# A change to a kernel

A Trainium2 kernel in Tile for eight cores. Each change is traced through the code before it is run; then its result is given, and at the end why.

## The inputs

From the reference program:

~~~python
D_MODEL = 1024
BATCH = 1
SEQ = 512
DEPTH = 2
CHUNK = 64
N_B_LAYERS = DEPTH // 2
N_A_LAYERS = DEPTH - N_B_LAYERS
SSM_EXPAND = 2
SSM_D_INNER = SSM_EXPAND * D_MODEL
SSM_HEAD_DIM = 64
SSM_HEADS = SSM_D_INNER // SSM_HEAD_DIM
SSM_GROUPS = 8
SSM_HEADS_PER_GROUP = SSM_HEADS // SSM_GROUPS
SSM_STATE = 128
SSM_CONV = 4
SSM_CONV_DIM = SSM_D_INNER + 2 * SSM_GROUPS * SSM_STATE
SSM_IN_DIM = 2 * SSM_D_INNER + 2 * SSM_GROUPS * SSM_STATE + SSM_HEADS
SSD_CHUNK = CHUNK
DT_MIN = 0.001
DT_MAX = 0.1
DIFF_HEAD_DIM = 64
DIFF_V_DIM = 2 * DIFF_HEAD_DIM
DIFF_HEADS = D_MODEL // DIFF_V_DIM
DIFF_WIDTH = DIFF_HEADS * DIFF_V_DIM
KV_DIM = DIFF_HEADS * 2 * DIFF_HEAD_DIM + DIFF_WIDTH
Q_BLOCK = 128
ALIBI_MAX_EXP = 8.0
EPS = 1e-5
kernel_name = "yoco_mamba2_diffattn_alibi_trunk"
_drawn_inputs = setup_float32
def setup_float32(seed: int = 0) -> dict:
    key = jax.random.key(0)
    ks = jax.random.split(key, 18)
    f32 = jnp.float32
    def nrm(k, shape, scale):
        return jax.random.normal(k, shape, f32) * scale
    def gain(k, shape):
        return 1.0 + 0.05 * jax.random.normal(k, shape, f32)
    x = jax.random.normal(ks[0], (BATCH, SEQ, D_MODEL), f32)
    a_norm_g = gain(ks[1], (N_A_LAYERS, D_MODEL))
    a_w_in = nrm(ks[2], (N_A_LAYERS, D_MODEL, SSM_IN_DIM), D_MODEL ** -0.5)
    a_conv_w = nrm(ks[3], (N_A_LAYERS, SSM_CONV, SSM_CONV_DIM), SSM_CONV ** -0.5)
    a_conv_b = nrm(ks[4], (N_A_LAYERS, SSM_CONV_DIM), 0.01)
    u = jax.random.uniform(ks[5], (N_A_LAYERS, SSM_HEADS), f32)
    dt0 = jnp.exp(u * (math.log(DT_MAX) - math.log(DT_MIN)) + math.log(DT_MIN))
    a_dt_bias = dt0 + jnp.log(-jnp.expm1(-dt0))
    a_a_log = jnp.log(jax.random.uniform(ks[6], (N_A_LAYERS, SSM_HEADS), f32, 1.0, 16.0))
    a_d_skip = gain(ks[7], (N_A_LAYERS, SSM_HEADS))
    a_gate_norm_g = gain(ks[8], (N_A_LAYERS, SSM_D_INNER))
    a_w_out = nrm(ks[9], (N_A_LAYERS, SSM_D_INNER, D_MODEL), SSM_D_INNER ** -0.5)
    kv_norm_g = gain(ks[10], (D_MODEL,))
    w_kv = nrm(ks[11], (D_MODEL, KV_DIM), D_MODEL ** -0.5)
    b_norm_g = gain(ks[12], (N_B_LAYERS, D_MODEL))
    b_w_in = nrm(ks[13], (N_B_LAYERS, D_MODEL, 2 * DIFF_WIDTH), D_MODEL ** -0.5)
    b_lambda = nrm(ks[14], (N_B_LAYERS, 4, DIFF_HEAD_DIM), 0.1)
    b_sub_g = gain(ks[15], (N_B_LAYERS, DIFF_V_DIM))
    b_w_out = nrm(ks[16], (N_B_LAYERS, DIFF_WIDTH, D_MODEL), DIFF_WIDTH ** -0.5)
    final_norm_g = gain(ks[17], (D_MODEL,))
    return {"x": x, "a_norm_g": a_norm_g, "a_w_in": a_w_in, "a_conv_w": a_conv_w,
            "a_conv_b": a_conv_b, "a_dt_bias": a_dt_bias, "a_a_log": a_a_log,
            "a_d_skip": a_d_skip, "a_gate_norm_g": a_gate_norm_g, "a_w_out": a_w_out,
            "kv_norm_g": kv_norm_g, "w_kv": w_kv, "b_norm_g": b_norm_g, "b_w_in": b_w_in,
            "b_lambda": b_lambda, "b_sub_g": b_sub_g, "b_w_out": b_w_out,
            "final_norm_g": final_norm_g}
def setup_float32(seed=0):
    import zlib
    import numpy as np
    out = dict(_drawn_inputs(seed))
    spreads = {}
    factors = {'a_conv_b': 5.005, 'kv_norm_g': 3.068, 'b_norm_g': 3.04, 'b_sub_g': 4.391}
    for name, (base, spread) in spreads.items():
        noise = np.random.default_rng([zlib.crc32(name.encode()), seed]).standard_normal(out[name].shape)
        drawn = base * np.exp(spread * noise) if base else spread * noise
        out[name] = __import__('jax').numpy.asarray(drawn.astype(out[name].dtype))
    for name, factor in factors.items():
        out[name] = (out[name] * factor).astype(out[name].dtype)
    return out
def setup_inputs():
    return {k: jnp.asarray(v).astype(jnp.bfloat16) for k, v in setup_float32(0).items()}
~~~

## The kernel

This version passes the check below. Parts that the changes do not touch are left out, as marked.

~~~python
import contextlib
import math
from concourse import mybir
import concourse.bass as bass
BF = mybir.dt.bfloat16
F32 = mybir.dt.float32
HF = mybir.dt.float16
ALU = mybir.AluOpType
AF = mybir.ActivationFunctionType
AX = mybir.AxisListType
GROUPS = [list(range(8))]
EPS = 1e-5
NP = 4
# ... lines 14 to 23 left out
        "a_d_skip": (None, eight),
    }
ET = mybir.EngineType
U16 = mybir.dt.uint16
def kernel(tc, ins, outs):
    nc = tc.nc
    out = outs[0][0]
    with tc.sbuf_pool(name="c", bufs=1) as cp, tc.sbuf_pool(name="w", bufs=2) as wp, \
# ... lines 32 to 38 stand in the diff
LAT = {"PE": dict(PE=0.0, DVE=.2, ACT=.2, POOL=.2), "ACT": dict(PE=.18, DVE=.05, ACT=.14, POOL=.14),
       "DVE": dict(PE=.15, DVE=.12, ACT=.13, POOL=.16, NET=1.1), "POOL": dict(PE=.12, DVE=.07, ACT=.1, POOL=.1)}
COL = .0656 / 128
class Plan:
    def __init__(self, nbanks):
        self.ops, self.writers, self.avail, self.nbanks = [], {}, {}, nbanks
    def op(self, alts, r, w, al=None, extra=0.0):
        if isinstance(alts, tuple):
            alts = [alts]
        deps = set()
        for k in list(r) + list(w):
            deps.update(self.writers.get(k, ()))
        for k in r:
            assert k in self.writers or k in self.avail, k
        o = dict(alts=alts, deps=sorted(deps), r=r, w=w, al=al, extra=extra, i=len(self.ops),
                 ready=max([self.avail.get(k, 0.0) for k in r] + [0.0]))
        self.ops.append(o)
        for k in w:
            self.writers.setdefault(k, []).append(o["i"])
        return o["i"]
    def lat(self, a, ea, eb):
        return self.ops[a]["extra"] + LAT.get(ea, {}).get(eb, 0.0)
    def schedule(self, free, prio=None, force=None):
        ops = self.ops
        succ = [[] for _ in ops]
        for o in ops:
            for d in o["deps"]:
                succ[d].append(o["i"])
        tail = [0.0] * len(ops)
        for o in reversed(ops):
            e, du, _ = o["alts"][0]
# ... lines 70 to 72 left out
        owner = {o["al"]: None for o in ops if o["al"]}
# ... lines 74 to 77 left out
        while left:
            cand = []
            for i in left:
# ... lines 81 to 83 left out
                if o["al"] and owner[o["al"]] is None and all(b is None for b in banks):
                    continue
                best = None
                for e, du, fn in (o["alts"] if not force or force[i] < 0 else o["alts"][force[i]:force[i] + 1]):
                    t = max([free[e], o["ready"]] + [done[d][0] + self.lat(d, done[d][1], e) for d in o["deps"]])
                    if o["al"] and owner[o["al"]] is None:
# ... lines 90 to 92 left out
                cand.append((best[1], best, i))
            assert cand, "no bank left"
            _, b0, _ = min(cand, key=lambda c: (c[0], c[2]))
            conf = [c for c in cand if c[1][2] == b0[2] and c[1][0] < b0[1] - 1e-9]
            _, (t, f, e, fn), i = max(conf, key=lambda c: (tail[c[2]], -c[2]))
            o = ops[i]
            bank = None
            if o["al"] and owner[o["al"]] is None:
                bank = min((b, n) for n, b in enumerate(banks) if b is not None)[1]
                owner[o["al"]] = bank
# ... lines 103 to 109 left out
            res.append((t, f, e, fn, i))
        self.owner = owner
        return sorted(res, key=lambda c: (c[0], c[4]))
def body(tc, nc, ins, out, cp, wp, pp):
    V, S, G, T = nc.vector, nc.scalar, nc.gpsimd, nc.tensor
    def const(shape, dt, name):
        return cp.tile(shape, dt, name=name)
# ... lines 117 to 120 left out
    S.preload_act_table_set("natural_log_exp_and_others")
    pid = nc.sync.partition_id()
    pida = nc.scalar.partition_id()
    pidv = nc.vector.partition_id()
    x = ins["x"][0]
    win = ins["a_w_in"][0].rearrange("(k p) c -> p k c", p=128)
    wx = const([128, 8, 256], BF, "wx")
    wb = const([128, 8, 128], BF, "wb")
    wc = const([128, 8, 128], BF, "wc")
    wz = const([128, 8, 256], BF, "wz")
    wdt = const([128, 8, 4], BF, "wdt")
    rows0 = const([8, 128], BF, "rows0")
# ... lines 133 to 138 stand in the diff
    xcol = const([128, 4, 128], BF, "xcol")
    wo = const([128, 16, 128], BF, "wo")
    w40 = const([128, 8, 4, 128], BF, "w40")
    w4 = const([128, 8, 4, 128], HF, "w4")
    wob = const([128, 8, 128], BF, "wob")
    lam4 = const([128, 4, 64], BF, "lam4")
    fg = const([128, 128], BF, "fg")
    subg = const([128, 128], BF, "subg")
    ld = nc.sync.dma_start
    la = nc.scalar.dma_start
    lg = nc.gpsimd.dma_start
# ... lines 150 to 160 stand in the diff
    ld(out=wdt[:], in_=win[:, :, bass.ds(pid * 4 + 6144, 4)])
# ... lines 162 to 167 stand in the diff
    ld(out=rows2[10:18, :], in_=ins["b_norm_g"][0].rearrange("(k p) -> k p", p=128))
    ld(out=xcol[:], in_=x.rearrange("(q p) c -> p q c", p=128)[:, :, bass.ds(pid * 128, 128)])
    ld(out=wo[:], in_=ins["a_w_out"][0].rearrange("(k p) c -> p k c", p=128))
    wkv = ins["w_kv"][:, :].rearrange("(k p) c -> p k c", p=128)
    wqg = ins["b_w_in"][0].rearrange("(k p) c -> p k c", p=128)
    ld(out=w40[:, :, 0, :], in_=wqg[:, :, bass.ds(pid * 128, 128)])
    ld(out=w40[:, :, 1, :], in_=wqg[:, :, bass.ds(pid * 128 + 1024, 128)])
    ld(out=w40[:, :, 2, :], in_=wkv[:, :, bass.ds(pid * 128, 128)])
    ld(out=w40[:, :, 3, :], in_=wkv[:, :, bass.ds(pid * 128 + 1024, 128)])
    ld(out=lam4[:], in_=ins["b_lambda"][0].partition_broadcast(128))
    ld(out=subg[:], in_=ins["b_sub_g"][0].partition_broadcast(128))
    ld(out=wob[:], in_=ins["b_w_out"][0].rearrange("(k p) c -> p k c", p=128))
    ld(out=fg[:], in_=ins["final_norm_g"][:].partition_broadcast(128))
# ... lines 181 to 193 left out
    P = Plan(7)
    P.avail.update(AVAIL)
    st = {}
    def bk(n, dt=F32):
        b = bankt[P.owner[n]]
        return b[:] if dt == F32 else b[:].bitcast(dt)
    def pe(n, cols):
        return n * max(.03, cols * COL)
    cc = None
    with contextlib.ExitStack() as stack, tc.manual_schedule(engines={ET.PE, ET.DVE, ET.Activation, ET.Pool}):
        def ag(dst, src, i, dur):
            kd = f"E{i}"
            def send():
                inc = cc.remote_dma_broadcast_einops(dst[:], src[:], remote_sem=cc.sems[i], repeat="R p f -> S p R f")
                cc.wait_inc(cc.sems[i], inc, acquire=[dst[:]])
            P.op(("POOL", .06, send), [f"pay{i}"], [f"trig{i}"], extra=.45)
            P.op(("NET", dur, None), [f"trig{i}"], [kd], extra=1.0)
        ones_bf = const([128, 512], BF, "ones_bf")
        ident = const([128, 128], HF, "ident")
        identb = const([128, 128], BF, "identb")
        tri_le = const([128, 128], HF, "tri_le")
# ... lines 215 to 222 stand in the diff
        asel(ident[:], ob, 1, -1, ALU.is_equal, "ones", "ident")
        asel(identb[:], ob, 1, -1, ALU.is_equal, "ones", "identb")
        for k, t, src in (("alog", alog, "a_a_log"), ("dtb", dtb, "a_dt_bias"), ("dsk", dsk, "a_d_skip")):
            P.op(("POOL", .53, lambda t=t, src=src: lg(out=t[:], in_=ins[src][0].partition_broadcast(128))), ["ident"], [k], extra=2.6)
        asel(tri_le[:], ob, -1, 1, ALU.is_ge, "ones", "tri_le")
        asel(tri_gt[:], ob, 1, -1, ALU.is_gt, "ones", "tri_gt")
        alibi = const([128, 512], F32, "alibi")
        slt = const([128, 8], F32, "slt")
        nslope = const([128, 1], F32, "nslope")
        P.op(("POOL", .5, lambda: G.iota(alibi[:], pattern=[[1, 512]], base=-384, channel_multiplier=-1,
                                         allow_small_or_imprecise_dtypes=True)), [], ["iota"])
        def slopes():
# ... lines 235 to 241 stand in the diff
            V.memset(alibi[0:64, 448:512], 1e9)
        P.op(("DVE", .6, al2), ["al1", "nslope"], ["alibi"])
        uT = const([128, 4, 515], HF, "uT")
        P.op(("DVE", .02, lambda: V.memset(uT[:, :, 0:3], 0.0)), [], ["uT0"])
        def rstd(ss, key, name, scale, eps=EPS):
            ms, r = const([128, 1], F32, "ms" + name), const([128, 1], F32, "rs" + name)
            P.op([("DVE", .07, lambda: V.tensor_scalar(ms[:], ss, scale, eps, ALU.mult, ALU.add)),
                  ("POOL", .15, lambda: G.tensor_scalar(ms[:], ss, scale, eps, ALU.mult, ALU.add))], [key], ["ms" + name])
            P.op(("POOL", .51, lambda: G.tensor_tensor(r[:], ms[:], negh[:], ALU.pow)), ["ms" + name, "negh"], ["rs" + name])
# ... lines 251 to 253 left out
        def rstd8(e, key, ms, name):
            r = const([128, 1], F32, "rs" + name)
            P.op(("DVE", .09, lambda: V.scalar_tensor_tensor(j8[:], e.bitcast(F32), 1.0 / 1024, eps8[:], ALU.mult, ALU.add,
                                                             accum_out=ms[:])), [key, "eps8"], ["ms" + name])
            P.op(("POOL", .51, lambda: G.tensor_tensor(r[:], ms[:], negh[:], ALU.pow)), ["ms" + name, "negh"], ["rs" + name])
            return r
        def scalemul(o, i, sc, n):
            return [("DVE", n[0], lambda: V.tensor_scalar(o, i, sc, None, ALU.mult)),
                    ("ACT", n[1], lambda: S.activation(o, i, AF.Copy, scale=sc))]
        def copy(o, i, nd, na, first="ACT"):
            a = [("ACT", na, lambda: S.copy(o, i)), ("DVE", nd, lambda: V.tensor_copy(o, i))]
            return a if first == "ACT" else a[::-1]
        cols1 = const([128, 28], F32, "cols1")
        diagw = const([128, 16, 128], HF, "diagw")
        hT = [const([128, 8, 256], HF, f"hT{a}") for a in range(2)]
        def hs(p, k):
            return hT[p // 2][:, k, 128 * (p % 2):128 * (p % 2) + 128]
# ... lines 271 to 277 stand in the diff
        rb = [const([128, 256], F32, f"rbx{a}") for a in range(2)]
        def norm(a):
            xa = xT[a]
            for i in range(2):
                o_, i_ = sqT[a][:, 4 * i:4 * i + 4, :], xa[:, 4 * i:4 * i + 4, :]
                P.op([("DVE", .56, lambda o_=o_, i_=i_: V.tensor_tensor(o_, i_, i_, ALU.mult)),
                      ("ACT", .95, lambda o_=o_, i_=i_: S.activation(o_, i_, AF.Square))], [f"xT{a}"], [f"sq{a}"])
            for i in range(4):
                def hd(i=i):
                    for k in (2 * i, 2 * i + 1):
                        V.tensor_scalar(hT[a][:, k, :], xa[:, k, :], cols1[:, k:k + 1], None, ALU.mult)
                def ha(i=i):
                    for k in (2 * i, 2 * i + 1):
                        S.activation(hT[a][:, k, :], xa[:, k, :], AF.Copy, scale=cols1[:, k:k + 1])
                def hp(i=i):
                    G.tensor_tensor(hT[a][:, 2 * i:2 * i + 2, :], xa[:, 2 * i:2 * i + 2, :],
                                    cols1[:, 2 * i:2 * i + 2].unsqueeze(2).to_broadcast([128, 2, 256]), ALU.mult)
                P.op([("DVE", .4, hd), ("ACT", .72, ha), ("POOL", 1.0, hp)], [f"xT{a}", "cols0"], [f"h{a}p{i // 2}"])
            n, bn = f"ssx{a}", f"bcx{a}"
            def ssm():
                for q in range(2):
                    for k in range(8):
                        T.matmul(bk(n)[:, q:q + 1], sqT[a][:, k, 128 * q:128 * q + 128], ones_bf[:, 0:1], start=(k == 0), stop=(k == 7))
            P.op(("PE", pe(16, 1), ssm), [f"sq{a}", "ones"], [n], al=n)
            ms = const([128, 2], F32, f"msx{a}")
            r_ = rs4[:, 2 * a:2 * a + 2]
            P.op(("DVE", .07, lambda: V.tensor_scalar(ms[:], bk(n)[:, 0:2], 1.0 / 1024, EPS, ALU.mult, ALU.add)), [n], [f"msx{a}"])
            P.op(("POOL", .67, lambda: G.tensor_tensor(r_, ms[:], negh[:].to_broadcast([128, 2]), ALU.pow)), [f"msx{a}", "negh"], [f"rs{a}"])
            P.op([("POOL", .15, lambda: G.tensor_scalar(rsh4[:, 2 * a:2 * a + 2], r_, 0.5, 0.0, ALU.mult, ALU.add)),
                  ("DVE", .07, lambda: V.tensor_scalar(rsh4[:, 2 * a:2 * a + 2], r_, 0.5, None, ALU.mult))], [f"rs{a}"], [f"rsh{a}x"])
# ... lines 308 to 312 left out
            P.op(("PE", pe(1, 256), lambda: T.matmul(bk(bn)[:, 0:256], ob, dr[:], start=True, stop=True)), [f"dr{a}", "ones"], [bn], al=bn)
            P.op([("ACT", .26, lambda: S.copy(rb[a][:], bk(bn)[:, 0:256])), ("DVE", .33, lambda: V.tensor_copy(rb[a][:], bk(bn)[:, 0:256]))],
                 [bn], [f"rb{a}x"])
        for a in range(2):
            norm(a)
        for b in range(4):
            def dwp(b=b):
                G.tensor_tensor(diagw[:, 4 * b:4 * b + 4, :], ident[:].unsqueeze(1).to_broadcast([128, 4, 128]),
                                cols1[:, 8 + 4 * b:12 + 4 * b].unsqueeze(2).to_broadcast([128, 4, 128]), ALU.mult)
            def dwd(b=b):
                for k in range(4):
                    V.tensor_scalar(diagw[:, 4 * b + k, :], ident[:], cols1[:, 8 + 4 * b + k:9 + 4 * b + k], None, ALU.mult)
            def dwa(b=b):
                for k in range(4):
                    S.activation(diagw[:, 4 * b + k, :], ident[:], AF.Copy, scale=cols1[:, 8 + 4 * b + k:9 + 4 * b + k])
            P.op([("POOL", 1.0, dwp), ("DVE", .65, dwd), ("ACT", 1.17, dwa)], ["cols1", "ident"], [f"diagw{b}"])
        nega = const([128, 4], F32, "nega")
        P.op(("ACT", .1, lambda: S.activation(nega[:], alog[:], AF.Exp)), ["alog"], ["nega"])
# ... lines 331 to 339 left out
        W = [wx[:, :, 0:128], wx[:, :, 128:256], wb, wc]
        xb = [const([128, 4, 256], HF, f"xb{a}") for a in range(2)]
        def uproj(a, g):
            n = f"u{a}{g}"
            for j in range(2):
                def mm(j=j):
                    for i in range(2):
                        for k in range(4 * j, 4 * j + 4):
                            T.matmul(bk(n)[:, 256 * i:256 * i + 256], W[2 * g + i][:, k, :], hT[a][:, k, :], start=(j == 0 and i == 0 and k == 0),
                                     stop=(k == 7), skip_group_check=True)
# ... lines 350 to 356 stand in the diff
                for i in range(2):
# ... lines 358 to 368 stand in the diff
        dtv, av, lnv, dt, adtf, adtr = (const(f16_, F32, n) for n in ("dtv", "av", "lnv", "dt", "adtf", "adtr"))
        adt = const(f16_, HF, "adt")
        e8 = const([128, 2, 4, 4], F32, "e8")
        R = [const([128, 4, 128], HF, f"R{p}") for p in range(NP)]
        def dtmm():
            for p in range(NP):
                for k in range(8):
                    T.matmul(bk("dp")[:, 4 * p:4 * p + 4], hs(p, k), wdt[:, k, :], start=(k == 0), stop=(k == 7))
        P.op(("PE", .85, dtmm), ["h0p0", "h0p1", "h1p0", "h1p1", "wdt"], ["dp"], al="dp")
        P.op(("DVE", .09, lambda: V.tensor_tensor(dtv[:], bk("dp")[:, 0:16].rearrange("p (a b) -> p a b", a=4),
                                                  rs4[:].unsqueeze(2).to_broadcast(f16_), ALU.mult)), ["dp", "rs0", "rs1"], ["dtv0"])
        P.op(("DVE", .09, lambda: V.tensor_tensor(dtv[:], dtv[:], dtb[:].unsqueeze(1).to_broadcast(f16_), ALU.add)), ["dtv0", "dtb"], ["dtv"])
        P.op(("DVE", .09, lambda: V.scalar_tensor_tensor(av[:], dtv[:], -1.0, dtv[:], ALU.mult, ALU.max)), ["dtv"], ["av"])
        def lns():
# ... lines 383 to 388 stand in the diff
        P.op(("DVE", .08, lambda: V.tensor_copy(adt[:], adtf[:])), ["adtf"], ["adt"])
        P.op(("DVE", .08, lambda: V.tensor_copy(adtr[:], adt[:])), ["adt"], ["adtr"])
        def cums():
            adt2 = adt[:].rearrange("p a b -> p (a b)")
# ... lines 393 to 399 stand in the diff
                                adtr[:, p, :].unsqueeze(2).to_broadcast([128, 4, 128]), ALU.mult)
            def rd():
                for hh in range(4):
                    V.tensor_scalar(R[p][:, hh, :], tri_le[:], adtr[:, p, hh:hh + 1], None, ALU.mult)
            def ra():
                for hh in range(4):
                    S.activation(R[p][:, hh, :], tri_le[:], AF.Copy, scale=adtr[:, p, hh:hh + 1])
            P.op([("POOL", 1.0, rp), ("DVE", .65, rd), ("ACT", 1.17, ra)], ["adtr", "tri_le"], [f"R{p}"])
        for a in range(2):
            for g in range(2):
                uproj(a, g)
        for p in range(NP):
            mkR(p)
        decs = [const([128, 4, 128], HF, f"dec{p}") for p in range(NP)]
        def seg(p, tab):
            sg, dec = f"seg{p}", decs[p]
            P.op(("PE", pe(1, 512), lambda: T.matmul(bk(sg), tri_gt[:], R[p][:].rearrange("p a b -> p (a b)"), start=True, stop=True)),
# ... lines 417 to 427 stand in the diff
            def zp():
                for k in range(8):
                    T.matmul(bk(zn)[:, 0:256], hs(p, k), wz[:, k, :], start=(k == 0), stop=(k == 7))
            P.op(("PE", pe(8, 256), zp), [f"h{a}p0", f"h{a}p1", "wz"], [zn], al=zn)
            P.op(("ACT", .28, lambda: S.activation(sz[p][:], bk(zn)[:, 0:256], AF.Silu, scale=rs4[:, p:p + 1])), [zn, "T1", f"rs{a}"], [f"sz{p}"])
            silus.append(f"sz{p}")
        for p in range(NP):
            zproj(p)
        P.op(("ACT", 1.28, lambda: S.preload_act_table_set("exp_and_others")), silus, ["exptab"])
        for p in range(NEARLY, NP):
            seg(p, "exptab")
        cols2 = const([128, 18], F32, "cols2")
        P.op(("PE", .07, lambda: T.transpose(bk("tpc", BF)[:, 0:18], rows2[:], identb[0:18, 0:18])), ["rows2", "identb"], ["tpc"], al="tpc")
        P.op(("DVE", .08, lambda: V.tensor_copy(cols2[:], bk("tpc", BF)[:, 0:18])), ["tpc"], ["cols2"])
# ... lines 442 to 444 left out
        def ssd(p):
            a = p // 2
            def xbp(b):
                return xb[a][:, b, 128 * (p % 2):128 * (p % 2) + 128]
            dec, M = decs[p], const([128, 4, 128], HF, f"M{p}")
            xdt, cbm = const([128, 4, 64], HF, f"xdt{p}"), const([128, 128], HF, f"cbm{p}")
            tr, cbn, yn_, yopn, stn, zn, tyn = (f"{n}{p}" for n in ("tr", "cbp", "y", "yop", "st", "z", "ty"))
            x0, x1 = f"xb{a}0", f"xb{a}1"
            def trx():
                for b in range(2):
                    T.transpose(bk(tr, HF)[:, b * 128:(b + 1) * 128], xbp(b), ident[:])
            P.op(("PE", pe(2, 128), trx), [x0, "ident"], [tr], al=tr)
            P.op(("DVE", .34, lambda: V.tensor_tensor(xdt[:], v4(bk(tr, HF)[:, 0:256]),
                                                      dt[:, p, :].unsqueeze(2).to_broadcast([128, 4, 64]), ALU.mult)),
                 [tr, "dt"], [f"xdt{p}"])
            def cbt():
                T.matmul(bk(cbn)[:, 0:128], xbp(2), xbp(3), start=True, stop=True)
                if p < NP - 1:
                    T.transpose(bk(cbn, HF)[:, 256:384], xbp(2), ident[:])
            P.op(("PE", pe(2, 128), cbt), [x1, "ident"], [cbn], al=cbn)
            P.op(("DVE", .2, lambda: V.tensor_tensor(cbm[:], bk(cbn)[:, 0:128], tri_le[:], ALU.mult)), [cbn, "tri_le"], [f"cbm{p}"])
            P.op(("DVE", .34, lambda: V.tensor_tensor(M[:], dec[:], cbm[:].unsqueeze(1).to_broadcast([128, 4, 128]), ALU.mult)),
                 [f"cbm{p}", f"dec{p}"], [f"M{p}"])
            if p < NP - 1:
                btok, x2 = const([128, 128], HF, f"btok{p}"), const([128, 4, 64], HF, f"x2_{p}")
                P.op([("ACT", .16, lambda: S.copy(btok[:], bk(cbn, HF)[:, 256:384])),
                      ("DVE", .13, lambda: V.tensor_copy(btok[:], bk(cbn, HF)[:, 256:384]))], [cbn], [f"btok{p}"])
                P.op([("DVE", .34, lambda: V.tensor_tensor(x2[:], xdt[:], dec[:, :, 127:128].to_broadcast([128, 4, 64]), ALU.mult)),
                      ("POOL", .57, lambda: G.tensor_tensor(x2[:], xdt[:], dec[:, :, 127:128].to_broadcast([128, 4, 64]), ALU.mult))],
                     [f"xdt{p}", f"dec{p}"], [f"x2{p}"])
                P.op(("PE", pe(1, 256), lambda: T.matmul(bk(stn)[:, 0:256], btok[:], x2[:].rearrange("p a b -> p (a b)"), start=True, stop=True)),
                     [f"btok{p}", f"x2{p}"], [stn], al=stn)
                if p == 0:
                    P.op([("ACT", .26, lambda: S.copy(Sb[0][:], bk(stn)[:, 0:256])),
                          ("DVE", .33, lambda: V.tensor_copy(Sb[0][:], bk(stn)[:, 0:256]))], [stn], ["Sb0"])
                else:
                    sd = const([128, 256], F32, f"sd{p}")
                    P.op([("POOL", .57, lambda: G.tensor_tensor(v4(sd[:]), v4(Sb[p - 1][:]), e8[:, 1, p, :].unsqueeze(2).to_broadcast([128, 4, 64]), ALU.mult)),
                          ("DVE", .34, lambda: V.tensor_tensor(v4(sd[:]), v4(Sb[p - 1][:]), e8[:, 1, p, :].unsqueeze(2).to_broadcast([128, 4, 64]), ALU.mult))],
                         [f"Sb{p - 1}", "e8"], [f"sd{p}"])
                    P.op(("DVE", .34, lambda: V.tensor_tensor(Sb[p][:], sd[:], bk(stn)[:, 0:256], ALU.add)), [f"sd{p}", stn], [f"Sb{p}"])
            if p > 0:
                yo = const([128, 256], HF, f"yo{p}")
                P.op(("PE", pe(1, 256), lambda: T.matmul(bk(yopn)[:, 0:256], xbp(3), Sb[p - 1][:], start=True, stop=True)),
                     [f"Sb{p - 1}", x1], [yopn], al=yopn)
                P.op(("DVE", .34, lambda: V.tensor_tensor(v4(yo[:]), v4(bk(yopn)[:, 0:256]),
                                                          e8[:, 0, p, :].unsqueeze(2).to_broadcast([128, 4, 64]), ALU.mult)),
                     [yopn, "e8"], [f"yo{p}"])
            def yd():
                y = bk(yn_)
                for b in range(2):
                    T.matmul(y[:, b * 128:(b + 1) * 128], xbp(b), diagd[:, b, :], start=(b == 0), stop=False, skip_group_check=True)
                for hh in range(4):
                    T.matmul(y[:, hh * 64:(hh + 1) * 64], M[:, hh, :], xdt[:, hh, :], start=False,
                             stop=(hh == 3 and p == 0), skip_group_check=True)
                if p > 0:
                    T.matmul(y[:, 0:256], ident[:], yo[:], start=False, stop=True, skip_group_check=True)
            P.op(("PE", pe(2, 128) + pe(4, 64) + (pe(1, 256) if p else 0), yd),
                 [x0, "diagd", f"M{p}", f"xdt{p}"] + ([f"yo{p}"] if p else []), [yn_], al=yn_)
# ... lines 504 to 506 left out
            P.op([("POOL", .1, lambda: G.memset(ug[:, 256:257], 16.0 * math.sqrt(EPS))),
                  ("DVE", .05, lambda: V.memset(ug[:, 256:257], 16.0 * math.sqrt(EPS)))], [], [f"uge{p}"])
            P.op(("DVE", .34, lambda: V.tensor_tensor(ug[:, 0:256], bk(yn_)[:, 0:256], sz[p][:], ALU.mult)), [yn_, f"sz{p}"], [f"ug{p}"])
            P.op(("ACT", .4, lambda: S.activation(junk[:, 0:257], ug[:], AF.Square, scale=1.0 / 16, accum_out=ss[:])), [f"ug{p}", f"uge{p}"], [f"ssg{p}"])
            P.op(("POOL", .51, lambda: G.tensor_tensor(r[:], ss[:], negh[:], ALU.pow)), [f"ssg{p}", "negh"], [f"rsg{p}"])
            yn = const([128, 256], HF, f"yn{p}")
            P.op(scalemul(yn[:], ug[:, 0:256], r[:], (.26, .4)), [f"ug{p}", f"rsg{p}"], [f"yn{p}"])
            def ty():
                for b in range(2):
                    T.transpose(bk(tyn, HF)[:, b * 128:(b + 1) * 128], yn[:, b * 128:(b + 1) * 128], ident[:])
            if p < NP - 1:
                P.op(("PE", pe(2, 128), ty), [f"yn{p}", "ident"], [tyn], al=tyn)
                def yta():
                    for b in range(2):
                        S.activation(yT[p][:, 128 * b:128 * b + 128], bk(tyn, HF)[:, 128 * b:128 * b + 128], AF.Copy, scale=cols2[:, b:b + 1])
                P.op([("DVE", .34, lambda: V.tensor_tensor(v4(yT[p][:], 2), v4(bk(tyn, HF)[:, 0:256], 2),
                                                           cols2[:, 0:2].unsqueeze(2).to_broadcast([128, 2, 128]), ALU.mult)),
                      ("ACT", .5, yta)], [tyn, "cols2"], [f"pay{p}"])
                ag(e1[p], yT[p], p, 1.46)
            else:
                for b in range(2):
                    def ty1(b=b):
                        T.transpose(bk(f"{tyn}{b}", HF)[:, 0:128], yn[:, b * 128:(b + 1) * 128], ident[:])
                    k = p if b == 0 else 16
                    P.op(("PE", pe(1, 128), ty1), [f"yn{p}", "ident"], [f"{tyn}{b}"], al=f"{tyn}{b}")
                    P.op([("DVE", .16, lambda b=b: V.tensor_scalar(yL[b][:], bk(f"{tyn}{b}", HF)[:, 0:128], cols2[:, b:b + 1], None, ALU.mult)),
                          ("ACT", .25, lambda b=b: S.activation(yL[b][:], bk(f"{tyn}{b}", HF)[:, 0:128], AF.Copy, scale=cols2[:, b:b + 1]))],
# ... lines 534 to 542 left out
        def lam2():
            V.scalar_tensor_tensor(neglam[:], le[:, 1:2], -LAMBDA_INIT, le[:, 0:1], ALU.add, ALU.subtract)
            V.tensor_scalar(subg2[:], subg[:], 0.5 * (1.0 - LAMBDA_INIT), None, ALU.mult)
        P.op(("DVE", .4, lam1), ["lam4"], ["lt"])
        P.op(("ACT", .1, lambda: S.activation(le[:], lt[:], AF.Exp)), ["lt", "exptab"], ["le"])
        P.op(("DVE", .22, lam2), ["le", "subg"], ["neglam", "subg2"])
        for i in range(2):
            for k in range(8):
# ... lines 551 to 553 left out
                P.op([("POOL", .57, lambda o_=o_, i_=i_, sc=sc: G.tensor_tensor(o_, i_, sc.unsqueeze(2).to_broadcast([128, 2, 128]), ALU.mult))]
                     + scalemul(o_, i_, sc, (.2, .36)), ["w40", "cols2"], ["w4"])
        def wout(p):
            n, sn = f"x1_{p}", f"sp{p}"
            sq = const([128, 128], BF, f"sq{p}")
            def part(b):
                if b != 1:
                    T.matmul(bk(n)[:, 0:128], xcol[:, p, :], identb[:], start=True, stop=False)
                for i in range(16):
                    if b is None or i % 2 == b:
                        e = e1[p][:, i // 2, (i % 2) * 128:(i % 2 + 1) * 128] if b is None else e1L[b][:, i // 2, :]
                        T.matmul(bk(n)[:, 0:128], wo[:, i, :], e, start=False, stop=(i == 15))
            if p < NP - 1:
                P.op(("PE", pe(17, 128), lambda: part(None)), [f"E{p}", "xcol", "wo", "identb"], [n], al=n)
            else:
                P.op(("PE", pe(9, 128), lambda: part(0)), [f"E{p}", "xcol", "wo", "identb"], [n], al=n)
                P.op(("PE", pe(8, 128), lambda: part(1)), ["E16", "wo"], [n], al=None)
            P.op(("ACT", .16, lambda: S.activation(sq[:], bk(n)[:, 0:128], AF.Square)), [n], [f"sq{p}"])
            o_ = pay2[p][:, 0:128].bitcast(HF)
            P.op([("DVE", .2, lambda: V.tensor_copy(o_, bk(n)[:, 0:128])), ("ACT", .16, lambda: S.copy(o_, bk(n)[:, 0:128]))], [n], [f"pay{4 + p}"])
            P.op(("PE", .03, lambda: T.matmul(bk(sn)[:, 0:1], sq[:], ones_bf[:, 0:1], start=True, stop=True)), [f"sq{p}", "ones"], [sn], al=sn)
            s_ = (pay2[p][:, 128:130] if p < NP - 1 else pay2s[:]).bitcast(F32)
            P.op([("DVE", .06, lambda: V.tensor_copy(s_, bk(sn)[:, 0:1])), ("ACT", .08, lambda: S.copy(s_, bk(sn)[:, 0:1]))], [sn],
                 [f"pay{4 + p}b" if p < NP - 1 else "pay17"])
            if p < NP - 1:
                P.writers[f"pay{4 + p}"] = P.writers[f"pay{4 + p}"] + P.writers[f"pay{4 + p}b"]
# ... lines 580 to 582 left out
        QT = [const([128, 128], HF, f"QT{p}") for p in range(NP)]
        KT = const([128, 512], HF, "KT")
        Vt = [const([128, 128], HF, f"Vt{p}") for p in range(NP)]
        Gt = [const([128, 128], F32, f"Gt{p}") for p in range(NP)]
        def qkv(p):
            E = f"E{4 + p}"
            x1 = [e2[p][:, k, 0:128].bitcast(HF) for k in range(8)]
            s2 = const([128, 1], F32, f"s2{p}")
            r = rstd8(e2[p][:, :, 128:130], E, s2, f"h{p}") if p < NP - 1 else rstd8(e2s[:], "E17", s2, f"h{p}")
            R_ = f"rsh{p}"
            qn, bn, vn = f"qk{p}", f"bc{p}", f"vg{p}"
            def qkm():
                for m in range(2):
# ... lines 596 to 607 stand in the diff
                    T.matmul(v4(bk(vn)[:, 0:256], 2), x1[k], w4[:, k, 1::2, :], start=(k == 0), stop=(k == 7))
            P.op(("PE", pe(8, 256), vgm), [E, "w4"], [vn], al=vn)
            P.op([("ACT", .25, lambda: S.activation(Vt[p][:], bk(vn)[:, 128:256], AF.Copy, scale=r[:])),
                  ("DVE", .2, lambda: V.tensor_scalar(Vt[p][:], bk(vn)[:, 128:256], r[:], None, ALU.mult))], [vn, R_], [f"V{p}"])
            P.op([("POOL", .15, lambda: G.tensor_scalar(rh[:], r[:], 0.5, 0.0, ALU.mult, ALU.add)),
                  ("DVE", .07, lambda: V.tensor_scalar(rh[:], r[:], 0.5, None, ALU.mult))], [R_], [f"rh{p}"])
            P.op(("ACT", .25, lambda: S.activation(tg[:], bk(vn)[:, 0:128], AF.Tanh, scale=rh[:])), [vn, f"rh{p}", "exptab"], [f"tg{p}"])
            P.op(("DVE", .2, lambda: V.scalar_tensor_tensor(g1[:], tg[:], 1.0, bk(vn)[:, 0:128], ALU.add, ALU.mult)), [f"tg{p}", vn], [f"g1{p}"])
            P.op(("DVE", .26, lambda: V.scalar_tensor_tensor(Gt[p][:], g1[:], r[:], subg2[:], ALU.mult, ALU.mult)), [f"g1{p}", R_, "subg2"], [f"G{p}"])
        def attn(p):
# ... lines 618 to 621 left out
            for i in range(2):
                n = f"s{p}{i}"
                sb = const([128, L], F32, f"sb{p}{i}")
                P.op(("PE", pe(1, L), lambda i=i, n=n: T.matmul(bk(n)[:, 0:L], QT[p][64 * i:64 * i + 64, :], KT[64 * i:64 * i + 64, 0:L], start=True, stop=True)),
                     [f"QT{p}"] + [f"KT{j}" for j in range(p + 1)], [n], al=n)
                P.op(("DVE", .19 + .135 * p, lambda i=i, n=n, sb=sb: V.tensor_tensor_reduce(
                    out=sb[:, 0:L], in0=bk(n)[:, 0:L], in1=alibi[:, 512 - L:512], scale=1.0, scalar=3e38,
                    op0=ALU.add, op1=ALU.min, accum_out=mn[:, i:i + 1])), [n, "alibi"], [f"sb{p}{i}"], extra=.02)
                P.op(("ACT", .39 + .105 * p, lambda i=i, sb=sb: S.activation(pm[i][:, 0:L], sb[:, 0:L], AF.Exp, bias=mn[:, i:i + 1], scale=-1.0,
# ... lines 631 to 633 left out
            P.op(("DVE", .22, lambda: V.tensor_scalar(d[1][:], ident[:], rc[:, 1:2], neglam[:], ALU.mult, ALU.mult)), [f"rc{p}", "neglam"], [f"d{p}b"])
            n, on_, tn = f"wT{p}", f"o{p}", f"to{p}"
            ws = const([128, 4, 128], HF, f"ws{p}")
            def wts():
                for kb in range(p + 1):
                    o_ = bk(n)[:, kb * 128:(kb + 1) * 128]
                    T.matmul(o_, pm[0][:, kb * 128:(kb + 1) * 128], d[0][:], start=True, stop=False)
                    T.matmul(o_, pm[1][:, kb * 128:(kb + 1) * 128], d[1][:], start=False, stop=True)
            P.op(("PE", pe(2 * (p + 1), 128), wts), [f"d{p}", f"d{p}b"], [n], al=n)
# ... lines 643 to 645 left out
            for lo, hi in ((0, hb), (hb, p + 1)):
                if hi > lo:
                    nn = hi - lo
                    wk.append(f"ws{p}{lo}")
                    P.op([("ACT", .05 + .108 * nn, lambda lo=lo, hi=hi: S.copy(w2[:, 128 * lo:128 * hi], bk(n)[:, 128 * lo:128 * hi])),
                          ("DVE", .07 + .133 * nn, lambda lo=lo, hi=hi: V.tensor_copy(w2[:, 128 * lo:128 * hi], bk(n)[:, 128 * lo:128 * hi]))],
                         [n], [wk[-1]])
            def pv():
                for kb in range(p + 1):
                    T.matmul(bk(on_)[:, 0:128], ws[:, kb, :], Vt[kb][:], start=(kb == 0), stop=(kb == p))
            P.op(("PE", pe(p + 1, 128), pv), wk + [f"V{j}" for j in range(p + 1)], [on_], al=on_)
            so, on = const([128, 1], F32, f"so{p}"), const([128, 128], HF, f"on{p}")
            P.op(("ACT", .25, lambda: S.activation(junk[:, 0:128], bk(on_)[:, 0:128], AF.Square, accum_out=so[:])), [on_], [f"so{p}"])
            r = rstd(so[:], f"so{p}", f"o{p}", 1.0 / 128)
            P.op(("DVE", .26, lambda: V.scalar_tensor_tensor(on[:], bk(on_)[:, 0:128], r[:], Gt[p][:], ALU.mult, ALU.mult)),
                 [on_, f"rso{p}", f"G{p}"], [f"on{p}"])
            P.op(("PE", pe(1, 128), lambda: T.transpose(bk(tn, HF)[:, 0:128], on[:], ident[:])), [f"on{p}", "ident"], [tn], al=tn)
            P.op([("DVE", .13, lambda: V.tensor_copy(oT[p][:], bk(tn, HF)[:, 0:128])), ("ACT", .16, lambda: S.copy(oT[p][:], bk(tn, HF)[:, 0:128]))],
                 [tn], [f"pay{8 + p}"])
            ag(e3[p], oT[p], 8 + p, .73)
        def proj(p):
            n = f"x2p{p}"
            def mm():
                T.matmul(bk(n)[:, 0:128], pay2[p][:, 0:128].bitcast(HF), ident[:], start=True, stop=False)
                for k in range(8):
                    T.matmul(bk(n)[:, 0:128], e3[p][:, k, :], wob[:, k, :], start=False, stop=(k == 7))
            P.op(("PE", pe(9, 128), mm), [f"E{8 + p}", "wob", "ident"], [n], al=n)
            P.op(("ACT", .25, lambda: S.activation(junk[:, 0:128], bk(n)[:, 0:128], AF.Square, accum_out=pay4[p][:, 128:130].bitcast(F32))),
                 [n], [f"pay{12 + p}b"])
            P.op(("DVE", .2, lambda: V.tensor_tensor(pay4[p][:, 0:128].bitcast(HF), bk(n)[:, 0:128], fg[:], ALU.mult)), [n, "fg"], [f"pay{12 + p}"])
            P.writers[f"pay{12 + p}"] = P.writers[f"pay{12 + p}"] + P.writers[f"pay{12 + p}b"]
            ag(e4[p], pay4[p], 12 + p, .74)
        def final(p):
            s5, o = const([128, 1], F32, f"s5{p}"), xT[p // 2][:, 4 * (p % 2):4 * (p % 2) + 4, :].rearrange("p a b -> p (a b)")
# ... lines 680 to 687 left out
            wout(p)
        for p in range(NP):
            qkv(p)
        for p in range(NP):
            attn(p)
        for p in range(NP):
            proj(p)
# ... lines 695 to 708 stand in the diff
                fn()
~~~

## The check

Each version is built for the chip and then run in the instruction-level simulator with its race detector on. The run must end, and the outputs must be finite and agree with the reference within bounds. A version can fail by a data race, a semaphore race, a deadlock, NaN or inf, wrong values, a read of memory that it has not written, or a refusal by the build. The simulator fills memory that was never written with NaN and refuses most reads of bytes that still belong to an earlier tile. Tile gives a tile its slot at its first write; tiles of one tag take their slots in the order in which the code first writes them, while other ready work may be reordered; a deadlock over slots is found when the kernel is built.

## Change 1, to the kernel above

~~~diff
--- before.py
+++ after.py
@@ -32,7 +32,8 @@
             tc.psum_pool(name="ps", bufs=1) as pp:
         body(tc, nc, ins, out, cp, wp, pp)
 NEARLY = 4
-AVAIL = dict(xT0=4.3, xT1=7.6, rows0=4.2, rows1=7.7, wx0=5.2, wx1=6.0, wdt=9.6, wb=9.1, rowsb=11.2, wc=11.1, wz=12.7,
+TANH = {0}
+AVAIL = dict(xT0=4.3, xT1=7.6, rows0=4.2, rows1=7.7, wx0=5.2, wx1=6.0, wdt=9.6, wb=9.1, rowsb=11.2, cb=11.3, wc=11.1, wz=12.7,
              rows2=12.8, xcol=13.5, wo=16.4, w40=22.2, lam4=22.5, subg=22.7, wob=24.1, fg=24.3)
 PRIO = None
 FORCE = None
@@ -133,6 +134,8 @@
     rows1 = const([16, 128], BF, "rows1")
     rows2 = const([18, 128], BF, "rows2")
     rowsb = const([4, 128], BF, "rowsb")
+    cbrow = const([128, 4, 128], BF, "cbrow")
+    G.memset(cbrow[:], 0.0)
     dtb = const([128, 4], BF, "dtb")
     alog = const([128, 4], BF, "alog")
     dsk = const([128, 4], BF, "dsk")
@@ -150,11 +153,11 @@
     cw = ins["a_conv_w"][0]
     cb = ins["a_conv_b"]
     xT = [const([128, 8, 256], BF, f"xT{a}") for a in range(2)]
-    for a in range(2):
-        nc.sync.dma_start_transpose(out=xT[a][:], in_=x[256 * a:256 * (a + 1), :])
+    nc.sync.dma_start_transpose(out=xT[0][:], in_=x[0:256, :])
+    ld(out=wx[:, 4:8, :], in_=win[:, 4:8, bass.ds(pid * 256 + 2048, 256)])
+    nc.sync.dma_start_transpose(out=xT[1][:], in_=x[256:512, :])
     la(out=rows0[:], in_=ins["a_norm_g"][0].rearrange("(k p) -> k p", p=128))
-    for i in range(2):
-        la(out=wx[:, 4 * i:4 * i + 4, :], in_=win[:, 4 * i:4 * i + 4, bass.ds(pida * 256 + 2048, 256)])
+    la(out=wx[:, 0:4, :], in_=win[:, 0:4, bass.ds(pida * 256 + 2048, 256)])
     la(out=rows1[0:8, :], in_=cw[:, bass.ds(pida * 256, 256)].rearrange("k (b c) -> b k c", b=2))
     la(out=rows1[8:16, :], in_=cw.rearrange("k (s c) -> s k c", c=1024)[2:4, :, bass.ds(pida * 128, 128)])
     ld(out=wb[:], in_=win[:, :, bass.ds(pid * 128 + 4096, 128)])
@@ -162,6 +165,9 @@
     ld(out=wc[:], in_=win[:, :, bass.ds(pid * 128 + 5120, 128)])
     ld(out=rowsb[0:2, :], in_=cb[0, bass.ds(pid * 256, 256)].rearrange("(b c) -> b c", b=2))
     ld(out=rowsb[2:4, :], in_=cb[0].rearrange("(s c) -> s c", c=1024)[2:4, bass.ds(pid * 128, 128)])
+    if TANH:
+        ld(out=cbrow[0:1, 0:2, :], in_=cb[:, bass.ds(pid * 256, 256)])
+        ld(out=cbrow[0:1, 2:4, :], in_=cb.rearrange("o (s c) -> o s c", c=1024)[:, 2:4, bass.ds(pid * 128, 128)])
     ld(out=wz[:], in_=win[:, :, bass.ds(pid * 256, 256)])
     ld(out=rows2[0:2, :], in_=ins["a_gate_norm_g"][0].rearrange("(k p) -> k p", p=128))
     ld(out=rows2[2:10, :], in_=ins["kv_norm_g"][:].rearrange("(k p) -> k p", p=128))
@@ -215,8 +221,11 @@
         tri_gt = const([128, 128], HF, "tri_gt")
         negh = const([128, 1], F32, "negh")
         ob = ones_bf[:, 0:128]
-        P.op(("DVE", .54, lambda: V.memset(ones_bf[:], 1.0)), [], ["ones"])
-        P.op(("DVE", .02, lambda: V.memset(negh[:], -0.5)), [], ["negh"])
+        V.memset(ones_bf[:], 1.0)
+        V.memset(negh[:], -0.5)
+        P.avail.update(ones=1.0, negh=1.0)
+        half_bf = const([128, 256], BF, "half_bf")
+        P.op(("DVE", .27, lambda: V.memset(half_bf[:], 0.5)), [], ["half"])
         def asel(o, i, cm, step, op, ki, ko):
             P.op(("POOL", .24, lambda: G.affine_select(out=o, in_=i, pattern=[[step, 128]], compare_op=op, fill=0.0, base=0,
                                                        channel_multiplier=cm)), [ki], [ko])
@@ -235,7 +244,7 @@
             for i in range(8):
                 V.memset(slt[:, i:i + 1], 2.0 ** -(i + 1))
             V.tensor_copy(nslope[:], slt[:, bass.ds(pidv, 1)])
-        P.op(("DVE", 1.0, slopes), [], ["nslope"])
+        P.op(("DVE", 1.7, slopes), [], ["nslope"])
         P.op(("DVE", .6, lambda: V.scalar_tensor_tensor(alibi[:], alibi[:], -1.0, alibi[:], ALU.mult, ALU.max)), ["iota"], ["al1"])
         def al2():
             V.tensor_scalar(alibi[:], alibi[:], nslope[:], None, ALU.mult)
@@ -271,7 +280,8 @@
         for n, t, lo, hi in (("0", rows0, 0, 8), ("1", rows1, 8, 24), ("b", rowsb, 24, 28)):
             P.op(("PE", .03, lambda n=n, t=t, m=hi - lo: T.transpose(bk("tpw" + n, BF)[:, 0:m], t[:], identb[0:m, 0:m])),
                  ["rows" + n, "identb"], ["tpw" + n], al="tpw" + n)
-            P.op(("DVE", .09, lambda n=n, lo=lo, hi=hi: V.tensor_copy(cols1[:, lo:hi], bk("tpw" + n, BF)[:, 0:hi - lo])), ["tpw" + n], ["cols" + n])
+            P.op(("DVE", .09, lambda n=n, lo=lo, hi=hi: V.tensor_scalar(
+                cols1[:, lo:hi], bk("tpw" + n, BF)[:, 0:hi - lo], 0.5 if n == "1" else 1.0, None, ALU.mult)), ["tpw" + n], ["cols" + n])
         junk = const([128, 512], BF, "junk")
         sqT = [const([128, 8, 256], BF, f"sqT{a}") for a in range(2)]
         rs4, rsh4 = const([128, 4], F32, "rs4"), const([128, 4], F32, "rsh4")
@@ -350,7 +360,7 @@
                 P.op(("PE", pe(8, 256), mm), [f"h{a}p{j}"] + ([f"wx{j}"] if g == 0 else ["wb", "wc"]), [n], al=n if j == 0 else None)
             P.op(("DVE", .6, lambda: V.tensor_tensor(uT[:, 2 * g:2 * g + 2, 3 + 256 * a:259 + 256 * a], bk(n).rearrange("p (a b) -> p a b", a=2),
                                                      rb[a][:].unsqueeze(1).to_broadcast([128, 2, 256]), ALU.mult)), [n, f"rb{a}x"], [f"uT{a}{g}"])
-        silus = []
+        silus, tanhs = [], []
         def conv(a, g):
             n = f"c{a}{g}"
             def mm():
@@ -358,11 +368,22 @@
                     b = 2 * g + i
                     for k in range(4):
                         T.matmul(bk(n)[:, 256 * i:256 * i + 256], diagw[:, b * 4 + k, :], uT[:, b, 256 * a + k:256 * a + k + 256],
-                                 start=(k == 0), stop=(k == 3))
-            P.op(("PE", pe(8, 256), mm), [f"uT{a}{g}", "uT0", f"uT0{g}", f"diagw{2 * g}", f"diagw{2 * g + 1}"], [n], al=n)
+                                 start=(k == 0), stop=(k == 3 and a not in TANH))
+                    if a in TANH:
+                        T.matmul(bk(n)[:, 256 * i:256 * i + 256], cbrow[:, b, :], half_bf[:], start=False, stop=True)
+            P.op(("PE", pe(10 if a in TANH else 8, 256), mm), [f"uT{a}{g}", "uT0", f"uT0{g}", f"diagw{2 * g}", f"diagw{2 * g + 1}"]
+                 + (["cb", "half"] if a in TANH else []), [n], al=n)
+            if a in TANH:
+                th = const([128, 512], HF, f"th{a}{g}")
+                P.op(("ACT", .48, lambda: S.activation(th[:], bk(n), AF.Tanh)), [n, "tab0"], ["th" + n])
+                P.op(("DVE", .6, lambda: V.scalar_tensor_tensor(xb[a][:, 2 * g:2 * g + 2, :], th[:].rearrange("p (a b) -> p a b", a=2), 1.0,
+                                                                bk(n).rearrange("p (a b) -> p a b", a=2), ALU.add, ALU.mult)),
+                     [n, "th" + n], [f"xb{a}{g}"])
+                tanhs.append("th" + n)
+                return
             for i in range(2):
                 b = 2 * g + i
-                P.op(("ACT", .36, lambda i=i, b=b: S.activation(xb[a][:, b, :], bk(n)[:, 256 * i:256 * i + 256], AF.Silu, bias=cols1[:, 24 + b:25 + b])),
+                P.op(("ACT", .36, lambda i=i, b=b: S.activation(xb[a][:, b, :], bk(n)[:, 256 * i:256 * i + 256], AF.Silu, scale=2.0, bias=cols1[:, 24 + b:25 + b])),
                      [n, "T1", "colsb"], [f"xb{a}{g}"])
             silus.append(f"xb{a}{g}")
         f16_ = [128, 4, 4]
@@ -383,6 +404,10 @@
             S.activation(av[:], av[:], AF.Exp, scale=-1.0)
             S.activation(lnv[:], av[:], AF.Ln, bias=1.0)
         P.op(("ACT", .36, lns), ["av", "nega"], ["lnv"])
+        if TANH:
+            P.op(("ACT", 1.28, lambda: S.preload_act_table_set("exp_and_others")), ["lnv", "nega"], ["tab0"])
+        else:
+            P.writers["tab0"] = P.writers["lnv"]
         P.op(("DVE", .09, lambda: V.scalar_tensor_tensor(dt[:], dtv[:], 0.0, lnv[:], ALU.max, ALU.add)), ["dtv", "lnv"], ["dt"])
         P.op(("DVE", .09, lambda: V.scalar_tensor_tensor(adtf[:], dt[:], -1.0, nega[:].unsqueeze(1).to_broadcast(f16_), ALU.mult, ALU.mult)),
              ["dt", "nega"], ["adtf"])
@@ -393,7 +418,7 @@
             T.matmul(bk("ap")[:, 0:16], tri_le[:], adt2, start=True, stop=True)
             T.matmul(bk("ap")[:, 16:32], ob, adt2, start=True, stop=True)
         P.op(("PE", .06, cums), ["adt", "tri_le", "ones"], ["ap"], al="ap")
-        P.op(("ACT", .08, lambda: S.activation(e8[:].rearrange("p a b c -> p (a b c)"), bk("ap")[:, 0:32], AF.Exp)), ["ap", "lnv"], ["e8"])
+        P.op(("ACT", .08, lambda: S.activation(e8[:].rearrange("p a b c -> p (a b c)"), bk("ap")[:, 0:32], AF.Exp)), ["ap", "tab0"], ["e8"])
         def mkR(p):
             def rp():
                 G.tensor_tensor(R[p][:], tri_le[:].unsqueeze(1).to_broadcast([128, 4, 128]),
@@ -417,11 +442,15 @@
                  [f"R{p}", "tri_gt"], [sg], al=sg)
             P.op(("ACT", .48, lambda: S.activation(dec[:].rearrange("p a b -> p (a b)"), bk(sg), AF.Exp)), [sg, tab], [f"dec{p}"])
         for p in range(NEARLY):
-            seg(p, "lnv")
-        P.op(("ACT", 1.28, lambda: S.preload_act_table_set("silu_and_others")), ["e8", "nega"] + [f"dec{p}" for p in range(NEARLY)], ["T1"])
+            seg(p, "tab0")
+        for a in sorted(TANH):
+            for g in range(2):
+                conv(a, g)
+        P.op(("ACT", 1.28, lambda: S.preload_act_table_set("silu_and_others")), ["e8", "nega"] + tanhs + [f"dec{p}" for p in range(NEARLY)], ["T1"])
         for a in range(2):
             for g in range(2):
-                conv(a, g)
+                if a not in TANH:
+                    conv(a, g)
         sz = [const([128, 256], F32, f"sz{p}") for p in range(NP)]
         def zproj(p):
             a, zn = p // 2, f"z{p}"
@@ -596,12 +625,12 @@
                     for k in range(8):
                         T.matmul(bk(qn)[:, 128 * m:128 * m + 128], w4[:, k, 2 * m, :], x1[k], start=(k == 0), stop=(k == 7))
             P.op(("PE", pe(16, 128), qkm), [E, "w4"], [qn], al=qn)
-            dg, rb = const([128, 128], HF, f"dg{p}"), const([128, 128], F32, f"rb{p}")
+            dg = const([128, 128], HF, f"dg{p}")
             P.op(("DVE", .16, lambda: V.tensor_scalar(dg[:], ident[:], r[:], None, ALU.mult)), [R_, "ident"], [f"dg{p}"])
-            P.op(("PE", pe(1, 128), lambda: T.matmul(bk(bn)[:, 0:128], ob, dg[:], start=True, stop=True)), [f"dg{p}", "ones"], [bn], al=bn)
-            P.op([("ACT", .16, lambda: S.copy(rb[:], bk(bn)[:, 0:128])), ("DVE", .2, lambda: V.tensor_copy(rb[:], bk(bn)[:, 0:128]))], [bn], [f"rb{p}"])
-            P.op(("DVE", .2, lambda: V.scalar_tensor_tensor(QT[p][:], bk(qn)[:, 0:128], -0.125, rb[:], ALU.mult, ALU.mult)), [qn, f"rb{p}"], [f"QT{p}"])
-            P.op(("DVE", .2, lambda: V.tensor_tensor(KT[:, 128 * p:128 * (p + 1)], bk(qn)[:, 128:256], rb[:], ALU.mult)), [qn, f"rb{p}"], [f"KT{p}"])
+            rb = lambda: bk(qn)[:, 256:384]
+            P.op(("PE", pe(1, 128), lambda: T.matmul(rb(), ob, dg[:], start=True, stop=True, skip_group_check=True)), [f"dg{p}", "ones", qn], [qn])
+            P.op(("DVE", .2, lambda: V.scalar_tensor_tensor(QT[p][:], bk(qn)[:, 0:128], -0.125, rb(), ALU.mult, ALU.mult)), [qn], [f"QT{p}"])
+            P.op(("DVE", .2, lambda: V.tensor_tensor(KT[:, 128 * p:128 * (p + 1)], bk(qn)[:, 128:256], rb(), ALU.mult)), [qn], [f"KT{p}"])
             tg, g1, rh = const([128, 128], F32, f"tg{p}"), const([128, 128], F32, f"g1{p}"), const([128, 1], F32, f"rh{p}")
             def vgm():
                 for k in range(8):
@@ -695,14 +724,14 @@
         for p in range(NP):
             final(p)
         res = P.schedule({"PE": 1.0, "DVE": .3, "ACT": 3.2, "POOL": 1.1, "NET": 0.0}, PRIO, FORCE)
-        last = 1.0
+        last = 1.3
         for t, f, e, fn, i in res:
             if cc is None and t > 12.0:
                 cc = stack.enter_context(tc.collective(replica_groups=GROUPS, shared_outs=[b[:] for b in e1 + e1L + e2 + [e2s] + e3 + e4], sems=18))
             if e == "PE":
                 n, c = t - last, .43 if t < 6 else .27
                 if n > .35:
-                    for _ in range(int((n - .05) / c)):
+                    for _ in range(int((n - (.3 if t < 8 else .05)) / c)):
                         T.matmul(bankt[7][:], ob, ones_bf[:], start=True, stop=True)
                 last = f
             if fn:
~~~

### Trace

1. The diff in order:
   - `TANH = {0}`, and `cb=11.3` in `AVAIL`.
   - `cbrow` [128,4,128] bf16, memset on Pool.
   - Loads reordered: `wx[:, 4:8]` moves to the sync queue between the two transposes.
   - Two DMAs into `cbrow[0:1]`.
   - `ones_bf` and `negh` memsets are issued directly; new `half_bf` [128,256].
   - `slopes` duration raised to 1.7.
   - `cols1` columns 8:24 halved.
   - `conv(0, g)` adds a bias matmul, a Tanh into `th0g`, and one STT into `xb[0]`.
   - A new `exp_and_others` preload writes `tab0`; `e8` and `seg` depend on it.
   - `T1` gains `tanhs`.
   - In `qkv`, the SBUF tile `rb{p}` and bank `bc{p}` go; the broadcast lands in `bk(qn)[:, 256:384]`.
   - `last = 1.3`, with a different filler count.

2. Who writes `cbrow` before PE reads it? `G.memset(cbrow[:], 0.0)` covers all 128 partitions. Then `ld(out=cbrow[0:1, 0:2, :], ...)` puts 256 values on partition 0, and the second load puts 2 × 128 values in slots 2 and 3. The first has an output of 1×2×128 and an input of 1×256, both 256 contiguous elements in the same order. `cb` is [1,4096], so `"o (s c) -> o s c"` with c=1024 gives [1,4,1024], and slots 2:4 are the B and C parts. For core 7 the first slice is 1792:2048 and the second 896:1024, both inside. The memset, the loads and the matmul touch one tile, whose overlaps Tile tracks. All 512 columns on all partitions are defined.

3. Does the `wx` move change which bytes arrive? Before, both halves came through `pida`; now k 0:4 uses `pida` and k 4:8 uses `pid`, with the same column offset 2048 + 256·pid. The destinations are disjoint. Both transposes stay on the sync queue, so they are one stream, and the plain load between them is not a transpose; the Trainium skill (DMA: Bandwidth & Descriptors) asks for serialization between transposing streams, and says that a transpose next to ordinary DMAs needs nothing. This move is harmless.

4. Are `ones` and `negh` readable without a writer op? `P.avail.update(ones=1.0, negh=1.0)` runs before any op reads them, so the assert in `op` holds. The memsets are traced ahead of all scheduled functions, so `asel`, the filler matmuls and the `pow` ops depend on real writes. `half` has its own op, and `conv` lists it.

5. Is the conv arithmetic the same? `cols1[:, 8:24]` is scaled by 0.5 and feeds only `diagw` in the printed lines. For a=0, block i=0 runs k=0 with start, then k=1,2,3, then `cbrow[:, b, :]` against `half_bf` with stop. The last adds 0.5·bias, since only partition 0 is nonzero. The bank holds v = u/2. Block i=1 restarts in columns 256:512; its start clears the bits of the bank, but block 0 is complete and its data stays. The STT gives (tanh(v)+1)·v = silu(u). For a=1, `scale=2.0` with the unscaled bias (columns 24:28 keep factor 1.0) gives silu(2v+b). Both agree with the old result. The STT takes `th` from SBUF and one input from PSUM, so it is legal.

6. Can Tanh run with a wrong table? `tab0` waits on `lnv` and `nega`, so Ln is finished. Tanh, `e8` and `dec0`–`dec3` need `tab0`. `T1` waits on `e8`, all `dec`, and `tanhs` (`thc00`, `thc01`). Silu work waits on `T1`, and `exptab` waits on `silus`, which now holds `xb10`, `xb11` and the sz keys. The Trainium skill (ScalarE: Activation LUTs) lists tanh beside exp in `exp_and_others`. The table order closes.

7. Space: `cbrow` 1024 B, `half_bf` 512 B and two `th` of 1024 B come to 3584 B; four `rb{p}` of 512 B leave, 2048 B. Net growth is 1536 B per partition, and the total cannot be formed from the printed lines.

8. Bank `qk{p}`, first as an accumulation question: does the new matmul's start destroy Q or K? `qkm` fills columns 0:128 and 128:256. The broadcast op lists `qn` as read and written, so it follows `qkm`. Its start clears status bits and leaves the data, and no later matmul accumulates into columns 0:256. The three regions hold Q, K and the broadcast of r. QT and KT depend on both writers of `qn`. The line that retires the bank is among those left out.

9. Same bank, now the operands. Before, QT was `scalar_tensor_tensor(QT, bk(qn)[:, 0:128], -0.125, rb[:])`, with `rb` an SBUF float32 tile copied out of `bc{p}`. Now `rb = lambda: bk(qn)[:, 256:384]`, so in0 is PSUM columns 0:128 and in1 is PSUM columns 256:384. KT likewise has in0 at 128:256 and in1 at 256:384. Is that legal for VectorE? The scalar here is the immediate -0.125, so both PSUM reads are tensor inputs, not pointer scalars. The Trainium skill (PSUM — Partial Sum Buffer) states that a VectorE instruction may take at most one tensor input from PSUM, and that given two the second is read as zeros with no error reported. The other printed two-tensor VectorE operations on a bank pair it with an SBUF tensor, for example `rb[a]` in `uproj` and `sz[p]` in `ssd`.

10. The effect run through for p=0: in1 is zero, so QT[0] = -0.125·q·0 = 0 and KT[:, 0:128] = 0. For p=2 and p=3 likewise. In `attn`, `bk(n)` from QT and KT is then zero, so `sb` holds only `alibi`, and Exp yields weights from distance alone. Both halves i=0 and i=1 give the same weights, so the difference scales one pattern by (1+neglam). All values stay finite: `alibi` masks with 1e9, the row minimum is the diagonal, and the sums are at least 1. The drawn inputs scale `kv_norm_g` and `b_norm_g` by about 3, which enlarges true scores, so losing them is not a small change.

11. The filler count: with `last = 1.3`, n is at least .35 before any filler, so `int((n - .3)/c)` is nonnegative. These matmuls write only `bankt[7]`, outside the planned seven banks.

12. Weighing: loads, bias matmul, table order and the shared bank's accumulation close. The two-PSUM-input reads in QT and KT do not close; they occur on every schedule and every p. By the stated behaviour they leave finite but wrong scores. What stays uncertain is whether the build refuses the operand pair or the simulator reads both inputs properly. The forecast is finite wrong values.

Verdict before the run: it gives wrong values (chance of passing: 36 in 100).

### Result

The version was refused by the build.

~~~text
AssertionError: tensor_tensor: in0 and in1 cannot both be in PSUM; an instruction reads at most one non-scalar input from PSUM (copy one to SBUF first)
~~~

## Trying a fix

Step 9 found the operand pair: QT and KT take `bk(qn)` columns as in0 and `rb()`, columns 256:384 of the same bank, as in1. The message's `tensor_tensor` is the form of the KT line. A repair supplies an SBUF in1 for both lines and can keep the shared bank.

~~~diff
--- before.py
+++ after.py
@@ -628,8 +628,9 @@
             dg = const([128, 128], HF, f"dg{p}")
             P.op(("DVE", .16, lambda: V.tensor_scalar(dg[:], ident[:], r[:], None, ALU.mult)), [R_, "ident"], [f"dg{p}"])
-            rb = lambda: bk(qn)[:, 256:384]
-            P.op(("PE", pe(1, 128), lambda: T.matmul(rb(), ob, dg[:], start=True, stop=True, skip_group_check=True)), [f"dg{p}", "ones", qn], [qn])
-            P.op(("DVE", .2, lambda: V.scalar_tensor_tensor(QT[p][:], bk(qn)[:, 0:128], -0.125, rb(), ALU.mult, ALU.mult)), [qn], [f"QT{p}"])
-            P.op(("DVE", .2, lambda: V.tensor_tensor(KT[:, 128 * p:128 * (p + 1)], bk(qn)[:, 128:256], rb(), ALU.mult)), [qn], [f"KT{p}"])
+            rb = const([128, 128], HF, f"rb{p}")
+            P.op(("PE", pe(1, 128), lambda: T.matmul(bk(qn)[:, 256:384], ob, dg[:], start=True, stop=True, skip_group_check=True)), [f"dg{p}", "ones", qn], [qn])
+            P.op([("ACT", .16, lambda: S.copy(rb[:], bk(qn)[:, 256:384])), ("DVE", .2, lambda: V.tensor_copy(rb[:], bk(qn)[:, 256:384]))], [qn], [f"rb{p}"])
+            P.op(("DVE", .2, lambda: V.scalar_tensor_tensor(QT[p][:], bk(qn)[:, 0:128], -0.125, rb[:], ALU.mult, ALU.mult)), [qn, f"rb{p}"], [f"QT{p}"])
+            P.op(("DVE", .2, lambda: V.tensor_tensor(KT[:, 128 * p:128 * (p + 1)], bk(qn)[:, 128:256], rb[:], ALU.mult)), [qn, f"rb{p}"], [f"KT{p}"])
             tg, g1, rh = const([128, 128], F32, f"tg{p}"), const([128, 128], F32, f"g1{p}"), const([128, 1], F32, f"rh{p}")
             def vgm():
~~~

QT and KT now pair one PSUM input with an SBUF tile that a copy fills after the broadcast. Float16 loses nothing, because each broadcast element is a single float16 value of `dg` times one. The four tiles cost 1024 bytes per partition, so growth over the original is 2560 bytes against a total that cannot be formed. The bank's retirement rests on left-out lines, and the refusal may have hidden a fault in a later op. The rest of the trace closes, so passing is likely. Chance of passing: 83 in 100.

The patched version passed the check.

The pass confirms that an SBUF in1 for QT and KT ends the refusal, that the float16 tiles fit, and that no further fault fails the check; the patched version was not run on a chip. The patch cures the fault. The broadcast stays in the bank of Q and K, so `bc{p}` stays gone, but the change's removal of the SBUF copy is given up.

## Why change 1 failed

A VectorE instruction may take at most one tensor input from PSUM; a scalar immediate or pointer does not count. The rule comes from the Trainium skill's PSUM page, which step 9 cites, and the build enforces it on the two operands of the `tensor_tensor` in the KT line. The message names only that form, so this run does not show whether the build also refuses the `scalar_tensor_tensor` of QT; the rule covers it all the same, since its in0 and in1 are both in PSUM.

Before the change, `rb` was a float32 SBUF tile copied out of `bc{p}`, which kept both lines legal. The build refuses, so no program exists.

The trace in hindsight. Steps 9 and 10 found the right lines and quoted the one-PSUM-input rule, but step 10 ran the kernel on as if a program existed, with in1 taken as zero. Step 12 then left "whether the build refuses the operand pair" uncertain and chose wrong values. The assumption was that the page's statement that no error is reported also covers the builder. The page describes the instruction being run, while the check lists "a refusal by the build" among the ways to fail, and the two PSUM operands are already visible when KT is issued. The refusal is met before any value exists, so it ranks first.

The 36 percent for passing also sat badly beside step 12's claim of a fault on every schedule. The byte sum of step 7 (3584 less 2048 is 1536) and the arithmetic of step 5 recount correctly.

No second fault was named, and the patched version's pass shows none.

To carry over. When a change drops a PSUM-to-SBUF copy and feeds the bank slice straight into a two-tensor VectorE instruction, check where the other tensor input lives: two in PSUM break an operand rule and are refused by the build before any value is computed.
